# A change to a kernel

A Trainium2 kernel in raw Bass. Each change is traced through the code before it is run; then its result is given, and at the end why.

## The inputs

From the reference program:

~~~python
D_MODEL = 1024
BATCH = 1
SEQ = 512
DEPTH = 1
MIX_WIDTH = D_MODEL
A_HEADS = 4
A_WIDTH = MIX_WIDTH // 2
A_HEAD_DIM = A_WIDTH // A_HEADS
CHUNK = 128
B_WIDTH = MIX_WIDTH - A_WIDTH
CONV_WIDTH = 3
IN_WIDTH = 2 * A_WIDTH + 3 * B_WIDTH
MEM_LEN = 256
X_HEADS = 4
X_HEAD_DIM = D_MODEL // X_HEADS
PEER_HEADS = 8
N_KEYS = 128
N_EXPERTS = N_KEYS * N_KEYS
PEER_TOPK = 16
D_KEY = 256
HALF_KEY = D_KEY // 2
PEER_BLOCK = 128
LN_EPS = 1e-5
DN_ALPHA = (2 * DEPTH) ** 0.25
DN_BETA = (8 * DEPTH) ** -0.25
kernel_name = "hybrid_sgu_shortconv_xattn_peer_deepnorm"
_drawn_inputs = setup_inputs
def setup_inputs(seed: int = 0) -> dict:
    key = jax.random.key(seed)
    ks = jax.random.split(key, 24)
    L, D = DEPTH, D_MODEL
    return {
        "x": _normal(ks[0], (BATCH, SEQ, D), 1.0),
        "mem": _normal(ks[1], (BATCH, MEM_LEN, D), 1.0),
        "w_in": _normal(ks[2], (L, D, IN_WIDTH), D ** -0.5),
        "b_in": _normal(ks[3], (L, IN_WIDTH), 0.02),
        "sgu_g": 1.0 + _normal(ks[4], (L, A_HEADS, A_HEAD_DIM), 0.02),
        "sgu_b": _normal(ks[5], (L, A_HEADS, A_HEAD_DIM), 0.02),
        "w_spatial": _normal(ks[6], (L, A_HEADS, CHUNK, CHUNK), CHUNK ** -0.5),
        "b_spatial": 1.0 + _normal(ks[7], (L, A_HEADS, CHUNK), 0.02),
        "conv_w": _normal(ks[8], (L, CONV_WIDTH, 1, B_WIDTH), CONV_WIDTH ** -0.5),
        "w_mix_out": _normal(ks[9], (L, MIX_WIDTH, D), MIX_WIDTH ** -0.5 * DN_BETA),
        "ln1_g": 1.0 + _normal(ks[10], (L, D), 0.02),
        "ln1_b": _normal(ks[11], (L, D), 0.02),
        "w_xq": _normal(ks[12], (L, D, D), D ** -0.5),
        "w_xkv": jnp.concatenate([_normal(ks[13], (L, D, D), D ** -0.5),
                                  _normal(ks[14], (L, D, D), D ** -0.5 * DN_BETA)], axis=-1),
        "w_xo": _normal(ks[15], (L, D, D), D ** -0.5 * DN_BETA),
        "ln2_g": 1.0 + _normal(ks[16], (L, D), 0.02),
        "ln2_b": _normal(ks[17], (L, D), 0.02),
        "w_pq": _normal(ks[18], (L, D, PEER_HEADS * D_KEY), D ** -0.5),
        "sub_keys": _normal(ks[19], (L, PEER_HEADS, 2, N_KEYS, HALF_KEY), HALF_KEY ** -0.5),
        "w_down": _normal(ks[20], (L, N_EXPERTS, D), D ** -0.5),
        "w_up": _normal(ks[21], (L, N_EXPERTS, D), DN_BETA),
        "ln3_g": 1.0 + _normal(ks[22], (L, D), 0.02),
        "ln3_b": _normal(ks[23], (L, D), 0.02),
    }
def setup_inputs(seed=0):
    import zlib
    import numpy as np
    out = dict(_drawn_inputs(seed))
    spreads = {}
    factors = {'sgu_g': 3.437, 'sgu_b': 3.823, 'b_spatial': 3.081, 'ln3_g': 2.823, 'ln3_b': 2.91}
    for name, (base, spread) in spreads.items():
        noise = np.random.default_rng([zlib.crc32(name.encode()), seed]).standard_normal(out[name].shape)
        drawn = base * np.exp(spread * noise) if base else spread * noise
        out[name] = __import__('jax').numpy.asarray(drawn.astype(out[name].dtype))
    for name, factor in factors.items():
        out[name] = (out[name] * factor).astype(out[name].dtype)
    return out
~~~

## The kernel

This version passes the check below. Parts that the changes do not touch are left out, as marked.

~~~python
# ... lines 1 to 6 stand in the diff
F16 = mybir.dt.float16
U32 = mybir.dt.uint32
ALU = mybir.AluOpType
ACT = mybir.ActivationFunctionType
AX = mybir.AxisListType
P = 128
D = 1024
S = 512
M = 256
KC = D // P
TB = S // P
# ... lines 18 to 21 left out
PH = 8
NK = 128
NS = 2 * PH
TOPK = 16
# ... lines 26 to 29 left out
U_K, U_VA, U_CONV, U_UA, U_MIX, U_V, U_XQ, U_XO, FRONT_UNITS = 0, 8, 12, 24, 28, 36, 44, 52, 60
LN1_ORDER = (2, 3, 0, 1)
RING = 4
class Count:
    def __init__(self, sem):
        self.sem, self.n = sem, 0
    def up(self, ins):
        ins.then_inc(self.sem, 1)
        self.n += 1
        return self.n
def held(eng, sem, value, passed):
    eng.wait_ge(sem, value)
    eng.sem_inc(passed, 1)
class Ring:
    def __init__(self, nc, ctx, name, t, units):
        self.nc, self.units, self.raw, self.w_hi, self.w_lo = nc, units, t["raw"], t["w_hi"], t["w_lo"]
        self.raw_full = [ctx.enter_context(nc.semaphore(f"{name}_raw_full{i}")) for i in range(RING)]
        self.hi_done = ctx.enter_context(nc.semaphore(f"{name}_hi_done"))
        self.split_done = ctx.enter_context(nc.semaphore(f"{name}_split_done"))
    def load_first(self, sp, s):
        sp.dma_start(self.raw[:, s, :], self.units[s]).then_inc(self.raw_full[s], 16)
    def high_first(self, act, s):
        act.wait_ge(self.raw_full[s], 16)
        self.nc.scalar.activation(self.w_hi[:, s, :], self.raw[:, s, :], ACT.Copy).then_inc(self.hi_done, 1)
    def low_first(self, pool, s):
        pool.wait_ge(self.hi_done, s + 1)
        self.nc.gpsimd.tensor_tensor(self.w_lo[:, s, :], self.raw[:, s, :], self.w_hi[:, s, :].bitcast(F32),
                                     ALU.subtract).then_inc(self.split_done, 1)
def front_block(nc, t, units, ring, next_ring):
    b_hi, b_lo, ps, ident = t["b_hi"], t["b_lo"], t["ps"], t["ident"]
    ctx = ExitStack()
    with ctx:
        def sb(name, shape, dt=F32):
            return ctx.enter_context(nc.sbuf_tensor(name, shape, dt))
        def sem(name):
            return ctx.enter_context(nc.semaphore(name))
        raw, w_hi, w_lo, raw_full, hi_done, split_done = (
# ... lines 67 to 102 left out
        unit_done = sem("unit_done")
# ... lines 104 to 120 left out
        dve_step = sem("dve_step")
        passed_pool = sem("passed_pool")
        block = ctx.enter_context(nc.Block())
        @block.sync
        def _(sp):
            sp.dma_start(kt[:], t["mem_t"]).then_inc(mem_full, 16)
            for u in range(RING):
                sp.dma_start(raw[:, u, :], units[u]).then_inc(raw_full[u], 16)
            sp.dma_start(xt_raw[:], t["x_t"]).then_inc(x_full, 16)
            with sp.Fori(1, FRONT_UNITS // RING) as r:
                for s in range(RING):
                    sp.wait_ge(split_done, RING * r + (s + 1 - RING))
                    sp.dma_start(raw[:, s, :], units[bass.ds(RING * r + s, 1)].rearrange("o p n -> (o p) n")
                                 ).then_inc(raw_full[s], 16)
            sp.wait_ge(x1_ready, TB)
            sp.dma_start(lng[:], t["ln2_g"].partition_broadcast(P)).then_inc(ln2_full, 16)
            sp.dma_start(lnb[:], t["ln2_b"].partition_broadcast(P)).then_inc(ln2_full, 16)
            for s in range(RING):
                sp.wait_ge(split_done, FRONT_UNITS + (s + 1 - RING))
                next_ring.load_first(sp, s)
            sp.wait_ge(x2_ready, TB)
            sp.dma_start(t["x2_d"].rearrange("b p d -> p b d"), xres[:]).then_inc(t["x2_stored"], 16)
        @block.gpsimd
        def _(pool):
            def split_low(r, s):
                u = RING * r + s
                held(pool, hi_done, u + 1, passed_pool)
                nc.gpsimd.tensor_tensor(w_lo[:, s, :], raw[:, s, :], w_hi[:, s, :].bitcast(F32),
                                        ALU.subtract).then_inc(split_done, 1)
            with pool.Fori(0, U_VA // RING) as r:
                for s in range(RING):
                    split_low(r, s)
            pool.wait_ge(par_full, 16 * 8)
            nc.gpsimd.affine_select(out=wst[:], in_=wst[:], pattern=[[0, AH], [1, P]], compare_op=ALU.is_ge,
                                    fill=0.0, base=0, channel_multiplier=-1).then_inc(ws_ready, 1)
            with pool.Fori(U_VA // RING, FRONT_UNITS // RING) as r:
                for s in range(RING):
                    split_low(r, s)
            for s in range(RING):
                pool.wait_ge(unit_done, FRONT_UNITS + (s + 1 - RING))
                next_ring.low_first(pool, s)
        @block.scalar
        def _(act):
            highs = iter(range(FRONT_UNITS))
            def high_parts(until):
                for u in highs:
                    s = u % RING
                    act.wait_ge(raw_full[s], 16 * (u // RING) + 16)
                    if u >= RING:
                        act.wait_ge(unit_done, u - RING + 1)
                    nc.scalar.activation(w_hi[:, s, :], raw[:, s, :], ACT.Copy).then_inc(hi_done, 1)
# ... lines 172 to 174 left out
            nc.scalar.activation(mem_t_hi, kt[:], ACT.Copy).then_inc(mem_hi, 1)
            high_parts(RING)
            act.wait_ge(x_full, 16)
            nc.scalar.activation(a_hi[:], xt_raw[:], ACT.Copy).then_inc(x_hi, 1)
# ... lines 179 to 196 left out
            for j in range(4):
                high_parts(U_CONV + 3 * (j + 1) + RING)
                act.wait_ge(z_read, 3 * j + 3)
                nc.scalar.activation(b_hi[:, 4 + j, :], y_t[:, j % 2, :], ACT.Copy).then_inc(yhi_done, 1)
            for j in range(4):
                high_parts(U_UA + j + 1 + RING)
                act.wait_ge(unit_done, U_UA + j + 1)
                nc.scalar.activation(u_t[:, j, :], ps[:, 4 + j, :], ACT.Gelu,
                                     bias=bcol[:, j:j + 1]).then_inc(u_ready, 1)
            for j in range(4):
                act.wait_ge(y_made, j + 1)
                nc.scalar.activation(b_hi[:, j, :], y_t[:, j % 2, :], ACT.Copy).then_inc(yhi_done, 1)
# ... lines 209 to 212 left out
            for b in range(TB):
                act.wait_ge(x1_tr, b + 1)
                nc.scalar.activation(a_hi[:, :, b * P:(b + 1) * P],
                                     ps[:, 2 * (b % 2):2 * (b % 2) + 2, :].rearrange("p a (c j) -> p (a c) j", j=P),
                                     ACT.Copy).then_inc(x1_hi, 1)
            for m in range(MB):
                nc.scalar.activation(v_hi[:, m, :], ps[:, 4 + 2 * m:6 + 2 * m, :], ACT.Copy).then_inc(vhi_done, 1)
            for e in range(KC):
                high_parts(U_XQ + e + 1 + RING)
                act.wait_ge(unit_done, U_XQ + e + 1)
                nc.scalar.activation(q_t[:, e, :], ps[:, e, :], ACT.Copy).then_inc(q_ready, 1)
# ... lines 224 to 255 left out
        def _(pe):
# ... lines 257 to 260 left out
            def by_token(u0, n, banks, x_hi_, x_lo_, order, first=0, part_ready=None, blockwise=False):
                for i in range(n):
# ... lines 263 to 267 left out
                    for b in order:
                        for h in range(2):
                            c, tk = slice(h * HALF, (h + 1) * HALF), slice(b * P, (b + 1) * P)
                            last = mm3(ps[:, banks + 2 * b + h, :], x_hi_[:, k, tk], x_lo_[:, k, tk],
# ... lines 272 to 275 left out
            def by_channel(u, bank, x_hi_, x_lo_, tokens=S):
                pe.wait_ge(split_done, u + 1)
                s = u % RING
                for k in range(KC):
                    c = slice(k * P, (k + 1) * P)
                    last = mm3(ps[:, bank, 0:tokens], w_hi[:, s, c], w_lo[:, s, c], x_hi_[:, k, :], x_lo_[:, k, :],
# ... lines 282 to 288 left out
            for u in range(4):
                pe.wait_ge(split_done, U_VA + u + 1)
                s = (U_VA + u) % RING
                for i in range(2):
                    k = 2 * u + i
                    c = slice(i * HALF, (i + 1) * HALF)
                    for b in range(TB):
                        tk = slice(b * P, (b + 1) * P)
                        last = mm3(ps[:, b, :], a_hi[:, k, tk], a_lo[:, k, tk], w_hi[:, s, c], w_lo[:, s, c],
# ... lines 298 to 306 left out
            for h in range(AH):
                for b in range(TB):
                    last = nc.tensor.matmul(ps[:, h, b * P:(b + 1) * P], tok[:, b, h * P:(h + 1) * P], wst[:, h, :],
# ... lines 310 to 320 left out
            for b in range(TB):
# ... lines 322 to 324 left out
                for e in range(KC):
                    last = nc.tensor.transpose(ps[:, 2 * (b % 2) + e // 4, (e % 4) * P:(e % 4 + 1) * P],
# ... lines 327 to 333 left out
            def scores(b):
                for h in range(XH):
                    for c in range(2):
                        last = nc.tensor.matmul(ps[:, 2 * b + h // 2, (h % 2) * M:(h % 2 + 1) * M],
                                                q_t[:, 2 * h + c, b * P:(b + 1) * P], kt[:, 2 * h + c, :],
                                                start=c == 0, stop=c == 1)
                last.then_inc(sc_done, 1)
            def turn_probs(b):
                pe.wait_ge(p_ready, b + 1)
                for h in range(XH):
                    for m in range(MB):
                        i = MB * h + m
                        last = nc.tensor.transpose(ps[:, 2 * b + i // 4, (i % 4) * P:(i % 4 + 1) * P],
# ... lines 347 to 357 left out
            for e in range(KC):
                for m in range(MB):
                    i = MB * (e // 2) + m
                    c = slice(e * P, (e + 1) * P)
                    last = mm3(ps[:, e, :], v_hi[:, m, c], v_lo[:, m, c], b_hi[:, i, :], b_lo[:, i, :],
# ... lines 363 to 366 left out
            for b in range(TB):
                pe.wait_ge(x2_ready, b + 1)
                for e in range(KC):
                    last = nc.tensor.transpose(ps[:, 2 * b + e // 4, (e % 4) * P:(e % 4 + 1) * P],
# ... lines 371 to 373 left out
        def _(dve):
            step, added = Count(dve_step), Count(res_added)
            def done():
                dve.wait_ge(dve_step, step.n)
# ... lines 378 to 419 left out
            def low_part(lo_, hi_, src, sem_):
                nc.vector.tensor_tensor(lo_, src, hi_.bitcast(F32), ALU.subtract).then_inc(sem_, 1)
# ... lines 422 to 426 left out
            for e in range(KC):
                dve.wait_ge(unit_done, U_K + e + 1)
                nc.vector.tensor_copy(kt[:, e, :], ps[:, e, 0:M]).then_inc(kt_done, 1)
            dve.wait_ge(par_full, 16 * 8)
            dve.wait_ge(unit_done, U_VA + 4)
# ... lines 432 to 457 left out
            for j in range(4):
                dve.wait_ge(unit_done, U_CONV + 3 * j + 1)
# ... lines 460 to 464 left out
                dve.wait_ge(unit_done, U_CONV + 3 * j + 2)
# ... lines 466 to 478 left out
                dve.wait_ge(unit_done, U_CONV + 3 * j + 3)
# ... lines 480 to 525 left out
            for b in range(TB):
# ... lines 527 to 529 left out
                for h in range(XH):
                    nc.vector.tensor_scalar(probs[:, b % 2, h, :], probs[:, b % 2, h, :], rs[:, b, h:h + 1], None,
                                            ALU.mult).then_inc(*((p_ready, 1) if h == XH - 1 else (dve_step, 1)))
# ... lines 533 to 547 left out
def top_subkeys(nc, k, step, done, s, scores):
    best, place, rest = k["best"], k["place"], k["rest"]
    for b in range(TB):
        step(nc.vector.max(best[:, s, b, 0:8], scores[:, b, :]))
    done()
    for b in range(TB):
        step(nc.vector.max_index(place[:, s, b, 0:8], best[:, s, b, 0:8], scores[:, b, :]))
        step(nc.vector.match_replace(rest[:, b, :], best[:, s, b, 0:8], scores[:, b, :], NEG))
    done()
    for b in range(TB):
        step(nc.vector.max(best[:, s, b, 8:16], rest[:, b, :]))
    done()
    for b in range(TB):
        step(nc.vector.max_index(place[:, s, b, 8:16], best[:, s, b, 8:16], rest[:, b, :]))
PAIRS = 64
PAIR_ROWS = ((0, 1, 16, 0), (1, 4, 8, 16), (4, 8, 4, 40), (8, 16, 1, 56))
def top_experts(nc, step, done, k, b, between):
# ... lines 565 to 568 left out
    shape = [P, PH, TOPK, TOPK]
# ... lines 570 to 591 left out
    nc.vector.tensor_tensor(k["ex"][:], top[:], top[:, :, 0:1].broadcast_to([P, PH, TOPK]),
                            ALU.subtract).then_inc(k["exp_in"], 1)
# ... lines 594 to 621 left out
    pk = [x.rearrange("p h (k i) -> p h k i", k=TOPK) for x in (whole0, whole1)]
    for side in range(2):
        step(nc.vector.tensor_tensor(pk[side], fif[:, side].unsqueeze(3).broadcast_to(shape),
                                     k["iota"][:, 0:TOPK].unsqueeze(1).unsqueeze(1).broadcast_to(shape), ALU.is_equal))
        between()
    done()
    for side in range(2):
        step(nc.vector.tensor_tensor(pk[side], pk[side], isd[:, :, side, :].unsqueeze(2).broadcast_to(shape), ALU.mult))
# ... lines 630 to 633 left out
    between()
    done()
def gates(nc, step, done, k, out):
    step(nc.vector.tensor_reduce(k["gsum"][:], k["ex"][:], AX.X, ALU.add))
    done()
# ... lines 639 to 778 stand in the diff
HK = PH * TOPK
TILES = NK
RT = 8
RJ = 2
HT = RT // 2
# ... lines 784 to 798 left out
PB = NK // PIECES
XB = 6
def down_tile(nc, t, ring, s):
    out, b_hi, b_lo = t["ps"][:, s, 0:DT], t["b_hi"], t["b_lo"]
    for c in range(KC):
        w = slice(c * P, (c + 1) * P)
        nc.tensor.matmul(out, ring.w_hi[:, s, w], b_hi[:, c, 0:DT], start=c == 0, stop=False)
        nc.tensor.matmul(out, ring.w_hi[:, s, w], b_lo[:, c, 0:DT], start=False, stop=False)
        last = nc.tensor.matmul(out, ring.w_lo[:, s, w], b_hi[:, c, 0:DT], start=False, stop=c == KC - 1)
    return last
CHOICE_DOTS = 10
BLOCK_DOTS = tuple(range(1, 17)) + (16,) + tuple(range(17, 31)) + (31, 31, 31)
def dot_steps():
    steps = []
    for b in range(DB):
        steps += [LEAD + BLOCK_TILES * b + i for i in BLOCK_DOTS]
# ... lines 815 to 821 stand in the diff
        def sb(name, shape, dt=F32):
            return ctx.enter_context(nc.sbuf_tensor(name, shape, dt))
        def sem(name):
            return ctx.enter_context(nc.semaphore(name))
        raw, w_hi, w_lo, raw_full, hi_done, split_done = (
            ring.raw, ring.w_hi, ring.w_lo, ring.raw_full, ring.hi_done, ring.split_done)
        act_t = sb("act_t", [P, ACTS, DT])
        gmat = sb("gmat", [P, NK, P])
        c0 = sb("c0", [P, PH, TOPK * TOPK])
# ... lines 831 to 834 left out
        gparts = sb("gparts", [P, 3, PH, TOPK])
        c1 = gb[:].rearrange("p q i g n j -> p (q i g n j)").bitcast(F32).rearrange("p (h i) -> p h i", h=PH)
        fi = eq_b[:].rearrange("p g n j -> p (g n j)").bitcast(U32)[:, 0:2 * HK].rearrange(
            "p (s h i) -> p s h i", s=2, h=PH)
        k = {"v16": t["v16"], "i16": t["i16"], "c0": c0[:], "c1": c1, "top": sb("top", [P, PH, TOPK]),
             "flat": sb("flat", [P, PH, TOPK], U32), "fi": fi,
# ... lines 841 to 856 left out
        flat_g = gmat[:].rearrange("p b j -> p (b j)")
# ... lines 858 to 862 left out
        tile_done = t["down_done"]
# ... lines 864 to 867 left out
        const_full, xb_ready = sem("const_full"), sem("xb_ready")
# ... lines 869 to 875 left out
        gate_full = [sem(f"gate_full{i}") for i in range(2)]
        h_ready, h_hi_done, h_split = sem("h_ready"), sem("h_hi_done"), sem("h_split")
        coef_done, x2_full, ln_full = sem("coef_done"), sem("x2_full"), sem("ln3_full")
        xb_full = sem("xb_full")
# ... lines 880 to 885 stand in the diff
        gathers = [max(LEAD, dots[m - ROWS] + (2 if dots[m] < tail else 1)) if m >= ROWS else LEAD for m in range(HK)]
# ... lines 887 to 892 stand in the diff
                sp.dma_start(raw[:, u % W4, :], src).then_inc(raw_full[u % W4], 16)
            def load_act(j):
                if j >= HS:
                    sp.wait_ge(h_split, j - HS + 1)
                sp.wait_ge(act_stored[j % ACTS], 16 * (j // ACTS) + 16)
                sp.dma_start(h_t[:, j % HS, :], t["act_d"][j]).then_inc(act_full[j % HS], 16)
            def load_gates(g):
                if g >= 2:
                    sp.wait_ge(h_ready, 2 * GG * (g - 1))
                sp.dma_start(gate_u[g % 2], t["gate_d"][:, :, g * GG * P:(g + 1) * GG * P].rearrange(
                    "b a (u j) -> a b u j", u=GG)).then_inc(gate_full[g % 2], 16)
            sp.dma_start(k["iota"][:], t["iota"].partition_broadcast(P)).then_inc(const_full, 16)
            sp.dma_start(xb_in, t["x2_d"][GB].rearrange("p (c j) -> p c j", c=KC)).then_inc(xb_full, 16)
            for u in range(TILES):
                sp.wait_ge(gelu_done, u + 1)
                sp.dma_start(t["act_d"][u], act_t[:, u % ACTS, :]).then_inc(act_stored[u % ACTS], 16)
                load(u + 2 * W4)
                if u == TILES - 24:
                    sp.wait_ge(picks_ready, DB)
                    sp.wait_ge(gate_stored, 16 * PIECES * KEPT)
                    load_gates(0)
                    load_gates(1)
                    for j in range(HS):
                        load_act(j)
            for j in range(HS, 2 * W4):
                load_act(j)
            load_gates(2)
            for j in range(TILES - 2 * W4):
                load(TILES + j + 2 * W4)
                load_act(j + 2 * W4)
                if j % GG == GG - 1 and j // GG + 3 < TILES // GG:
                    load_gates(j // GG + 3)
                if j == TILES - 16:
                    sp.wait_ge(h_ready, 2 * late_tiles)
                    sp.dma_start(xres[:, 0:DB, :], t["x2_d"][0:DB].rearrange("b p d -> p b d")).then_inc(x2_full, 16)
                    sp.dma_start(lng, t["ln3_g"].partition_broadcast(P)).then_inc(ln_full, 16)
                    sp.dma_start(lnb, t["ln3_b"].partition_broadcast(P)).then_inc(ln_full, 16)
            for b in range(TB):
                sp.wait_ge(res_ready, b + 1)
                sp.dma_start(out[0, b * P:(b + 1) * P, :], xres[:, b, :]).then_inc(out_done, 16)
# ... lines 933 to 938 stand in the diff
                nc.gpsimd.tensor_tensor(w_lo[:, s, :], raw[:, s, :], w_hi[:, s, :].bitcast(F32),
                                        ALU.subtract).then_inc(split_done, 1)
            def gather(r):
                j, m = r % ROWS, r % HK
                if r >= ROWS:
                    pool.wait_ge(row_free, r - ROWS + 1)
                nc.gpsimd.indirect_dma_start(rows[:, j, :], None, t["w_down"] if r < HK else t["w_up"],
                                             bass.IndirectOffsetOnAxis(ap=expert[:, m:m + 1], axis=0)
                                             ).then_inc(row_full[j], 16)
            for u in range(TILES):
                if 0 < u < SPLIT_TILE:
                    split_low(u + W4 - 1)
                if u == LEAD:
                    pool.wait_ge(experts_ready, 1)
                for m in range(HK):
                    if min(gathers[m], TILES - 1) == u:
                        gather(m)
            for j in range(TILES):
                if j == 0:
                    for m in range(ROWS - 1):
                        gather(HK + m)
                if j + ROWS - 1 < HK:
# ... lines 961 to 966 stand in the diff
                nc.scalar.activation(w_hi[:, u % W4, :], raw[:, u % W4, :], ACT.Copy).then_inc(hi_done, 1)
            def gelu(u):
                act.wait_ge(tile_done, u + 1)
                if u >= ACTS:
# ... lines 971 to 975 left out
            def gate_out(b, rho):
                for i in range(2):
                    act.wait_ge(half_done, halves * b + 2 * rho + i + 1)
                    c = slice(RT * rho + HT * i, RT * rho + HT * i + HT)
                    nc.scalar.activation(gmat[:, :, c].rearrange("p b j -> p j b"),
                                         ps[:, 4 + i, :].rearrange("p (j b) -> p j b", j=HT),
                                         ACT.Copy).then_inc(half_free, 1)
# ... lines 983 to 987 left out
            def h_high(j):
# ... lines 989 to 991 left out
                nc.scalar.activation(h_slot(b_hi, j % W4), h_t[:, j % HS, :].rearrange("p (b j) -> p b j", b=DB),
                                     ACT.Copy).then_inc(h_hi_done, 1)
            for u in range(TILES):
                gelu(u)
                high_part(u + W4)
                b, i = divmod(u - LEAD, BLOCK_TILES)
                if u == W4 - 1:
                    act.wait_ge(xb_full, 16)
                    nc.scalar.activation(xb.rearrange("p i (c j) -> p (i c) j", j=P), xb_in, ACT.Copy
                                         ).then_inc(xb_ready, 1)
                if u == EXP_TILE - 1:
                    exponent(1)
                if u >= LEAD and b < DB and i == EXP_TILE:
                    exponent(b + 2)
                if u >= LEAD and b < DB and i >= CHOICE_TILES:
# ... lines 1007 to 1018 left out
            for j in range(TILES):
                if j + 3 < TILES:
                    h_high(j + 3)
                if j + W4 < TILES:
                    high_part(TILES + j + W4)
            act.wait_ge(var_ready, 1)
# ... lines 1025 to 1030 stand in the diff
                    pe.wait_ge(half_free, halves * b)
                for i, src in enumerate((k["ab"][:, 0], k["ab"][:, 1], gparts[:, 1], gparts[:, 2])):
                    last = nc.tensor.transpose(ps[:, 4, i * P:(i + 1) * P], src.rearrange("p h k -> p (h k)"), ident[:])
                last.then_inc(picks_turned, 1)
            def gate_round(b, rho):
                q = rho % 2
                pe.wait_ge(gb_ready, ROUNDS * b + rho + 1)
                for i in range(2):
# ... lines 1039 to 1041 left out
                    for n in range(HT):
                        o = ps[:, 4 + i, n * P:(n + 1) * P]
                        g, j = divmod(HT * i + n, RJ)
                        nc.tensor.matmul(o, eq_a[:, q, g, :, j], gb[:, q, 0, g, :, j], start=True, stop=False,
                                         skip_group_check=True)
                        last = nc.tensor.matmul(o, eq_a[:, q, g, :, j], gb[:, q, 1, g, :, j], start=False, stop=True,
                                                skip_group_check=True)
                    last.then_inc(half_done, 1)
            for u in range(W4, TILES):
# ... lines 1051 to 1053 left out
                pe.wait_ge(split_done, u + 1)
                pe.wait_ge(gelu_done, u - W4 + 1)
                down_tile(nc, t, ring, u % W4).then_inc(tile_done, 1)
# ... lines 1057 to 1059 left out
            for j in range(TILES):
                s = (TILES + j) % W4
                pe.wait_ge(split_done, TILES + j + 1)
# ... lines 1063 to 1065 left out
                hh, hl = h_slot(b_hi, j % W4), h_slot(b_lo, j % W4)
                for b in range(DB):
                    for h in range(2):
                        c = slice(h * HALF, (h + 1) * HALF)
                        o = ps[:, 2 * b + h, :]
                        nc.tensor.matmul(o, hh[:, b, :], w_hi[:, s, c], start=j == 0, stop=False)
                        nc.tensor.matmul(o, hh[:, b, :], w_lo[:, s, c], start=False, stop=False)
                        last = nc.tensor.matmul(o, hl[:, b, :], w_hi[:, s, c], start=False, stop=j == TILES - 1)
                    if j == TILES - 1 and b < DB - 1:
                        last.then_inc(block_done, 1)
# ... lines 1076 to 1081 stand in the diff
                dve.wait_ge(dve_step, step_count.n)
            def dot(m):
                j = m % ROWS
                dve.wait_ge(row_full[j], 16 * (m // ROWS) + 16)
                row = rows[:, j, :].rearrange("p (i c) -> p i c", i=2)
# ... lines 1087 to 1102 left out
            def low(j):
                dve.wait_ge(h_hi_done, j + 1)
                nc.vector.tensor_tensor(h_slot(b_lo, j % W4), h_t[:, j % HS, :].rearrange("p (b j) -> p b j", b=DB),
                                        h_slot(b_hi, j % W4).bitcast(F32), ALU.subtract).then_inc(h_split, 1)
            def split_low(u):
                s = u % W4
                dve.wait_ge(hi_done, u + 1)
                nc.vector.tensor_tensor(w_lo[:, s, :], raw[:, s, :], w_hi[:, s, :].bitcast(F32),
                                        ALU.subtract).then_inc(split_done, 1)
# ... lines 1112 to 1118 left out
            def split_low(u):
                s = u % W4
                dve.wait_ge(hi_done, u + 1)
                nc.vector.tensor_tensor(w_lo[:, s, :], raw[:, s, :], w_hi[:, s, :].bitcast(F32),
                                        ALU.subtract).then_inc(split_done, 1)
# ... lines 1124 to 1136 left out
            for b in range(DB):
                if b:
                    dve.wait_ge(half_done, halves * b)
                first = made[0]
# ... lines 1141 to 1150 left out
                nc.vector.tensor_tensor(gparts[:, 2], gparts[:, 0], gparts[:, 1], ALU.subtract).then_inc(picks_ready, 1)
# ... lines 1152 to 1174 left out
            for u in range(tail, TILES):
# ... lines 1176 to 1180 left out
                if u == SPLIT_TILE:
                    dve.wait_ge(split_done, SPLIT_TILE + W4 - 1)
# ... lines 1183 to 1246 left out
def build(nc, ins, out):
    ctx = ExitStack()
    with ctx:
        def sb(name, shape, dt=F32):
            return ctx.enter_context(nc.sbuf_tensor(name, shape, dt))
        t = dict(ins)
# ... lines 1253 to 1256 left out
        t["expert"], t["gate"], t["dn"] = sb("expert", [P, HK], U32), sb("gate", [P, PH, TOPK]), sb("dn", [P, HK])
        t["ps"] = ctx.enter_context(nc.psum_tensor("ps", [P, 8, HALF], F32))
        t["raw"], t["w_hi"], t["w_lo"] = (sb("raw", [P, RING, D]), sb("w_hi", [P, RING, D], F32R),
                                          sb("w_lo", [P, RING, D], F32R))
        t["x2_stored"], t["down_done"] = (ctx.enter_context(nc.semaphore(name)) for name in ("x2_stored", "down_done"))
        rings = [Ring(nc, ctx, name, t, units) for name, units in (
            ("front", ins["units"]), ("query", ins["units"][FRONT_UNITS:]), ("down", ins["down_t"]))]
        t["v16"] = sb("v16", [P, TB, NS, TOPK])
        t["i16"] = sb("i16", [P, TB, NS, TOPK])
# ... lines 1266 to 1273 stand in the diff
    c = np.ascontiguousarray
    def by_rows(w):
        return w.reshape(-1, P, D)
    def by_columns(w):
        return w.reshape(KC, P, -1, P).transpose(2, 1, 0, 3).reshape(-1, P, D)
# ... lines 1279 to 1284 left out
    units = np.concatenate([by_columns(w_xkv[0][:, :D]), va, conv, by_columns(w[:, :a]), mix[KC // 2:], mix[:KC // 2],
                            by_rows(w_xkv[0][:, D:]), by_columns(w_xq[0]), by_rows(w_xo[0]), by_columns(w_pq[0])])
    return {
        "units": units,
        "mem_t": c(mem[0].T.reshape(KC, P, M).transpose(1, 0, 2)),
        "x_t": c(x[0].T.reshape(KC, P, S).transpose(1, 0, 2)),
# ... lines 1291 to 1304 left out
def kernel(**inputs):
# ... lines 1306 to 1310 left out
    ins = {k[3:]: nc.dram_tensor(k, v.shape, mybir.dt.from_np(v.dtype), kind="ExternalInput").ap()
# ... lines 1312 to 1316 left out
~~~

## The check

Each version is built for the chip and then run in the instruction-level simulator with its race detector on. The run must end, and the outputs must be finite and agree with the reference within bounds. A version can fail by a data race, a semaphore race, a deadlock, NaN or inf, wrong values, a read of memory that it has not written, or a refusal by the build. The simulator fills memory that was never written with NaN and refuses most reads of bytes that still belong to an earlier tile.

## Change 1, to the kernel above

~~~diff
--- before.py
+++ after.py
@@ -1,6 +1,7 @@
 import concourse.bass as bass
 from concourse import mybir
 from contextlib import ExitStack
+from itertools import accumulate
 F32 = mybir.dt.float32
 F32R = mybir.dt.float32r
 BF16 = mybir.dt.bfloat16
@@ -639,140 +640,133 @@
     step(nc.vector.reciprocal(k["gsum"][:], k["gsum"][:]))
     done()
     step(nc.vector.tensor_tensor(out, k["ex"][:], k["gsum"][:].unsqueeze(2).broadcast_to([P, PH, TOPK]), ALU.mult))
-def scores_block(nc, t, units, ring, next_ring):
+def score_parts(nc, ctx, t, units, ring, next_ring, room):
     b_hi, b_lo, ps = t["b_hi"], t["b_lo"], t["ps"]
-    ctx = ExitStack()
-    with ctx:
-        def sb(name, shape, dt=F32):
-            return ctx.enter_context(nc.sbuf_tensor(name, shape, dt))
-        def sem(name):
-            return ctx.enter_context(nc.semaphore(name))
-        raw, w_hi, w_lo, raw_full, hi_done, split_done = (
-            ring.raw, ring.w_hi, ring.w_lo, ring.raw_full, ring.hi_done, ring.split_done)
-        sc = sb("sc", [P, RING, TB, NK])
-        k = {"best": sb("best", [P, RING, TB, TOPK]), "place": sb("place", [P, RING, TB, TOPK], U32),
-             "rest": sb("rest", [P, TB, NK])}
-        skt = sb("skt", [P, NS, NK])
-        qs = sb("qs", [P, RING, S])
-        skt_full = sem("skt_full")
-        unit_done = sem("unit2_done")
-        qs_ready, ss_done, sc_ready = sem("qs_ready"), sem("ss_done"), sem("sc_ready")
-        passed_pool, passed_dve = sem("passed_pool2"), sem("passed_dve2")
-        dve_step = sem("dve2_step")
-        rounds = NS // RING
-        block = ctx.enter_context(nc.Block())
-        @block.sync
-        def _(sp):
-            sp.wait_ge(t["x2_stored"], 16)
-            sp.dma_start(skt[:], t["skt"]).then_inc(skt_full, 16)
-            with sp.Fori(1, rounds) as r:
-                for s in range(RING):
-                    sp.wait_ge(split_done, RING * r + (s + 1 - RING))
-                    sp.dma_start(raw[:, s, :], units[bass.ds(RING * r + s, 1)].rearrange("o p n -> (o p) n")
-                                 ).then_inc(raw_full[s], 16)
+    def sem(name):
+        return ctx.enter_context(nc.semaphore(name))
+    raw, w_hi, w_lo, raw_full, hi_done, split_done = (
+        ring.raw, ring.w_hi, ring.w_lo, ring.raw_full, ring.hi_done, ring.split_done)
+    sizes = (RING * S, NS * NK, RING * S, TB * NK, RING * TB * TOPK, RING * TB * TOPK)
+    ends = list(accumulate(sizes))
+    sc, skt, qs, rest, best, place = (room[:, e - n:e] for n, e in zip(sizes, ends))
+    sc = sc.rearrange("p (r b n) -> p r b n", r=RING, b=TB)
+    skt, qs = skt.rearrange("p (u n) -> p u n", u=NS), qs.rearrange("p (r n) -> p r n", r=RING)
+    best, place = (x.rearrange("p (r b i) -> p r b i", r=RING, b=TB) for x in (best, place.bitcast(U32)))
+    k = {"best": best, "place": place, "rest": rest.rearrange("p (b n) -> p b n", b=TB)}
+    skt_full = sem("skt_full")
+    unit_done = sem("unit2_done")
+    qs_ready, ss_done, sc_ready = sem("qs_ready"), sem("ss_done"), sem("sc_ready")
+    passed_pool, passed_dve = sem("passed_pool2"), sem("passed_dve2")
+    dve_step = sem("dve2_step")
+    rounds = NS // RING
+    def scores_sp(sp):
+        sp.wait_ge(t["x2_stored"], 16)
+        sp.dma_start(skt, t["skt"]).then_inc(skt_full, 16)
+        with sp.Fori(1, rounds) as r:
             for s in range(RING):
-                sp.wait_ge(split_done, NS + (s + 1 - RING))
-                next_ring.load_first(sp, s)
+                sp.wait_ge(split_done, RING * r + (s + 1 - RING))
+                sp.dma_start(raw[:, s, :], units[bass.ds(RING * r + s, 1)].rearrange("o p n -> (o p) n")
+                             ).then_inc(raw_full[s], 16)
+        for s in range(RING):
+            sp.wait_ge(split_done, NS + (s + 1 - RING))
+            next_ring.load_first(sp, s)
+        for s in range(RING):
+            sp.wait_ge(next_ring.split_done, s + 1)
+            sp.dma_start(raw[:, s, :], next_ring.units[RING + s]).then_inc(next_ring.raw_full[s], 16)
+    def scores_pool(pool):
+        def split_low(r, s):
+            u = RING * r + s
+            held(pool, hi_done, u + 1, passed_pool)
+            nc.gpsimd.tensor_tensor(w_lo[:, s, :], raw[:, s, :], w_hi[:, s, :].bitcast(F32),
+                                    ALU.subtract).then_inc(split_done, 1)
+        with pool.Fori(1, rounds) as r:
             for s in range(RING):
-                sp.wait_ge(next_ring.split_done, s + 1)
-                sp.dma_start(raw[:, s, :], next_ring.units[RING + s]).then_inc(next_ring.raw_full[s], 16)
-        @block.gpsimd
-        def _(pool):
-            def split_low(r, s):
-                u = RING * r + s
-                held(pool, hi_done, u + 1, passed_pool)
-                nc.gpsimd.tensor_tensor(w_lo[:, s, :], raw[:, s, :], w_hi[:, s, :].bitcast(F32),
-                                        ALU.subtract).then_inc(split_done, 1)
-            with pool.Fori(1, rounds) as r:
-                for s in range(RING):
-                    split_low(r, s)
+                split_low(r, s)
+        for s in range(RING):
+            pool.wait_ge(unit_done, NS + (s + 1 - RING))
+            next_ring.low_first(pool, s)
+    def scores_pe(pe):
+        def queries(r, s):
+            u = RING * r + s
+            pe.wait_ge(split_done, u + 1)
+            for k in range(KC):
+                c = slice(k * P, (k + 1) * P)
+                nc.tensor.matmul(ps[:, s, :], w_hi[:, s, c], b_hi[:, k, :], start=k == 0, stop=False)
+                nc.tensor.matmul(ps[:, s, :], w_hi[:, s, c], b_lo[:, k, :], start=False, stop=False)
+                last = nc.tensor.matmul(ps[:, s, :], w_lo[:, s, c], b_hi[:, k, :], start=False, stop=k == KC - 1)
+            last.then_inc(unit_done, 1)
+        def scores(r, s, first=False):
+            u = RING * r + s
+            pe.wait_ge(qs_ready, u + 1)
+            if not first:
+                pe.wait_ge(sc_ready, u - (RING - 1))
+            for b in range(TB):
+                last = nc.tensor.matmul(ps[:, 4 + s, b * P:(b + 1) * P], qs[:, s, b * P:(b + 1) * P],
+                                        skt[:, bass.ds(u, 1), :].rearrange("p o n -> p (o n)"),
+                                        start=True, stop=True, skip_group_check=True)
+            last.then_inc(ss_done, 1)
+        queries(0, 0)
+        pe.wait_ge(skt_full, 16)
+        for s in range(1, RING):
+            queries(0, s)
+            scores(0, s - 1, first=True)
+        queries(1, 0)
+        scores(0, RING - 1, first=True)
+        for s in range(1, RING):
+            queries(1, s)
+            scores(1, s - 1)
+        with pe.Fori(2, rounds) as r:
             for s in range(RING):
-                pool.wait_ge(unit_done, NS + (s + 1 - RING))
-                next_ring.low_first(pool, s)
-        @block.tensor
-        def _(pe):
-            def queries(r, s):
-                u = RING * r + s
-                pe.wait_ge(split_done, u + 1)
-                for k in range(KC):
-                    c = slice(k * P, (k + 1) * P)
-                    nc.tensor.matmul(ps[:, s, :], w_hi[:, s, c], b_hi[:, k, :], start=k == 0, stop=False)
-                    nc.tensor.matmul(ps[:, s, :], w_hi[:, s, c], b_lo[:, k, :], start=False, stop=False)
-                    last = nc.tensor.matmul(ps[:, s, :], w_lo[:, s, c], b_hi[:, k, :], start=False, stop=k == KC - 1)
-                last.then_inc(unit_done, 1)
-            def scores(r, s, first=False):
-                u = RING * r + s
-                pe.wait_ge(qs_ready, u + 1)
-                if not first:
-                    pe.wait_ge(sc_ready, u - (RING - 1))
-                for b in range(TB):
-                    last = nc.tensor.matmul(ps[:, 4 + s, b * P:(b + 1) * P], qs[:, s, b * P:(b + 1) * P],
-                                            skt[:, bass.ds(u, 1), :].rearrange("p o n -> p (o n)"),
-                                            start=True, stop=True, skip_group_check=True)
-                last.then_inc(ss_done, 1)
-            queries(0, 0)
-            pe.wait_ge(skt_full, 16)
-            for s in range(1, RING):
-                queries(0, s)
-                scores(0, s - 1, first=True)
-            queries(1, 0)
-            scores(0, RING - 1, first=True)
-            for s in range(1, RING):
-                queries(1, s)
-                scores(1, s - 1)
-            with pe.Fori(2, rounds) as r:
-                for s in range(RING):
-                    queries(r, s)
-                    scores(r if s else r - 1, (s - 1) % RING)
-            scores(rounds - 1, RING - 1)
+                queries(r, s)
+                scores(r if s else r - 1, (s - 1) % RING)
+        scores(rounds - 1, RING - 1)
+        for s in range(RING):
+            pe.wait_ge(next_ring.split_done, s + 1)
+            pe.wait_ge(qs_ready, NS + (s + 1 - RING))
+            down_tile(nc, t, next_ring, s).then_inc(t["down_done"], 1)
+    def scores_act(act):
+        def high_part(r, s):
+            u = RING * r + s
+            act.wait_ge(raw_full[s], 16 * r + 16)
+            act.wait_ge(unit_done, u - (RING - 1))
+            nc.scalar.activation(w_hi[:, s, :], raw[:, s, :], ACT.Copy).then_inc(hi_done, 1)
+        def queries_out(r, s, first):
+            u = RING * r + s
+            act.wait_ge(unit_done, u + 1)
+            if not first:
+                act.wait_ge(ss_done, u - (RING - 1))
+            nc.scalar.activation(qs[:, s, :], ps[:, s, :], ACT.Copy).then_inc(qs_ready, 1)
+        for s in range(RING):
+            high_part(1, s)
+            queries_out(0, s, True)
+        with act.Fori(1, rounds - 1) as r:
             for s in range(RING):
-                pe.wait_ge(next_ring.split_done, s + 1)
-                pe.wait_ge(qs_ready, NS + (s + 1 - RING))
-                down_tile(nc, t, next_ring, s).then_inc(t["down_done"], 1)
-        @block.scalar
-        def _(act):
-            def high_part(r, s):
-                u = RING * r + s
-                act.wait_ge(raw_full[s], 16 * r + 16)
-                act.wait_ge(unit_done, u - (RING - 1))
-                nc.scalar.activation(w_hi[:, s, :], raw[:, s, :], ACT.Copy).then_inc(hi_done, 1)
-            def queries_out(r, s, first):
-                u = RING * r + s
-                act.wait_ge(unit_done, u + 1)
-                if not first:
-                    act.wait_ge(ss_done, u - (RING - 1))
-                nc.scalar.activation(qs[:, s, :], ps[:, s, :], ACT.Copy).then_inc(qs_ready, 1)
+                high_part(r + 1, s)
+                queries_out(r, s, False)
+        for s in range(RING):
+            queries_out(rounds - 1, s, False)
+            next_ring.high_first(act, s)
+    def scores_dve(dve):
+        steps = Count(dve_step)
+        def done():
+            dve.wait_ge(dve_step, steps.n)
+        with dve.Fori(0, rounds) as r:
+            dve.sem_clear(dve_step)
+            steps.n = 0
             for s in range(RING):
-                high_part(1, s)
-                queries_out(0, s, True)
-            with act.Fori(1, rounds - 1) as r:
-                for s in range(RING):
-                    high_part(r + 1, s)
-                    queries_out(r, s, False)
-            for s in range(RING):
-                queries_out(rounds - 1, s, False)
-                next_ring.high_first(act, s)
-        @block.vector
-        def _(dve):
-            steps = Count(dve_step)
-            def done():
-                dve.wait_ge(dve_step, steps.n)
-            with dve.Fori(0, rounds) as r:
-                dve.sem_clear(dve_step)
-                steps.n = 0
-                for s in range(RING):
-                    dve.wait_ge(ss_done, RING * r + (s + 1))
-                    nc.vector.tensor_copy(sc[:, s], ps[:, 4 + s, :].rearrange("p (b n) -> p b n", b=TB)
-                                          ).then_inc(sc_ready, 1)
-                    held(dve, sc_ready, RING * r + (s + 1), passed_dve)
-                    top_subkeys(nc, k, steps.up, done, s, sc[:, s])
-                    done()
-                    unit = bass.ds(RING * r + s, 1)
-                    steps.up(nc.vector.tensor_copy(t["v16"][:, :, unit, :].rearrange("p b o n -> p b (o n)"),
-                                                   k["best"][:, s]))
-                    steps.up(nc.vector.tensor_copy(t["i16"][:, :, unit, :].rearrange("p b o n -> p b (o n)"),
-                                                   k["place"][:, s]))
-                done()
+                dve.wait_ge(ss_done, RING * r + (s + 1))
+                nc.vector.tensor_copy(sc[:, s], ps[:, 4 + s, :].rearrange("p (b n) -> p b n", b=TB)
+                                      ).then_inc(sc_ready, 1)
+                held(dve, sc_ready, RING * r + (s + 1), passed_dve)
+                top_subkeys(nc, k, steps.up, done, s, sc[:, s])
+                done()
+                unit = bass.ds(RING * r + s, 1)
+                steps.up(nc.vector.tensor_copy(t["v16"][:, :, unit, :].rearrange("p b o n -> p b (o n)"),
+                                               k["best"][:, s]))
+                steps.up(nc.vector.tensor_copy(t["i16"][:, :, unit, :].rearrange("p b o n -> p b (o n)"),
+                                               k["place"][:, s]))
+            done()
+    return scores_sp, scores_pool, scores_pe, scores_act, scores_dve
 DB = TB - 1
 DT = DB * P
 GB = TB - 1
@@ -815,7 +809,7 @@
     first = LEAD + BLOCK_TILES * DB
     left = HK - len(steps)
     return steps + [first + i * (TILES - first) // left for i in range(left)]
-def peer_block(nc, t, out, ring):
+def peer_block(nc, t, units, out, query_ring, ring):
     b_hi, b_lo, ps, ident = t["b_hi"], t["b_lo"], t["ps"], t["ident"]
     ctx = ExitStack()
     with ctx:
@@ -880,6 +874,8 @@
         block_done, res_added = sem("block4_done"), sem("res4_added")
         var_ready, sd_ready, res_ready, out_done = sem("var4_ready"), sem("sd4_ready"), sem("res_ready"), sem("out_done")
         dve_step = sem("dve3_step")
+        scores_sp, scores_pool, scores_pe, scores_act, scores_dve = score_parts(
+            nc, ctx, t, units, query_ring, ring, flat_g[:, 0:8192])
         block = ctx.enter_context(nc.Block())
         dots = dot_steps()
         tail = LEAD + BLOCK_TILES * DB
@@ -887,6 +883,7 @@
         halves = 2 * ROUNDS
         @block.sync
         def _(sp):
+            scores_sp(sp)
             def load(u):
                 sp.wait_ge(split_done, u - W4 + 1)
                 src = t["down_t"][u] if u < TILES else t["up_t"][u - TILES]
@@ -933,6 +930,7 @@
             sp.wait_ge(out_done, 16 * TB)
         @block.gpsimd
         def _(pool):
+            scores_pool(pool)
             def split_low(u):
                 s = u % W4
                 pool.wait_ge(hi_done, u + 1)
@@ -961,6 +959,7 @@
                     gather(HK + ROWS - 1 + j)
         @block.scalar
         def _(act):
+            scores_act(act)
             def high_part(u):
                 act.wait_ge(raw_full[u % W4], 16 * (u // W4) + 16)
                 act.wait_ge(tile_done, u - W4 + 1)
@@ -1025,6 +1024,7 @@
             nc.scalar.activation(sd[:], vc[:], ACT.Sqrt).then_inc(sd_ready, 1)
         @block.tensor
         def _(pe):
+            scores_pe(pe)
             def turn_picks(b):
                 pe.wait_ge(picks_ready, b + 1)
                 if b:
@@ -1076,6 +1076,7 @@
                 last.then_inc(tile_done, 1)
         @block.vector
         def _(dve):
+            scores_dve(dve)
             step_count = Count(dve_step)
             step = step_count.up
             def done():
@@ -1266,8 +1267,7 @@
         t["b_hi"] = sb("b_hi", [P, KC, S], F32R)
         t["b_lo"] = sb("b_lo", [P, KC, S], F32R)
         front_block(nc, t, ins["units"], rings[0], rings[1])
-        scores_block(nc, t, ins["units"][FRONT_UNITS:], rings[1], rings[2])
-        peer_block(nc, t, out, rings[2])
+        peer_block(nc, t, ins["units"][FRONT_UNITS:], out, rings[1], rings[2])
 def layout(x, mem, w_in, b_in, sgu_g, sgu_b, w_spatial, b_spatial, conv_w, w_mix_out, ln1_g, ln1_b, w_xq, w_xkv,
            w_xo, ln2_g, ln2_b, w_pq, sub_keys, w_down, w_up, ln3_g, ln3_b):
     import numpy as np
~~~

### Trace

1. The diff, in order.
 - Import: `accumulate` is added.
 - `scores_block` becomes `score_parts`. The tensors `sc`, `skt`, `qs`, `rest`, `best` and `place` become views of `room`. Semaphores keep their names. The five engine bodies become functions, with PSUM banks 0..3 (`ps[:, s, :]`) for queries and 4..7 (`ps[:, 4 + s, ...]`) for scores. Its `nc.Block()` is gone.
 - `peer_block` gains `units` and `query_ring`, and calls `score_parts` with `flat_g[:, 0:8192]`, a view of `gmat`.
 - Each of the peer's engine bodies starts with its scores function.
 - `build` drops the `scores_block` call.

2. Does `room` hold the six views? The sizes are 4*512 = 2048, 16*128 = 2048, 2048, 4*128 = 512, 4*4*16 = 256 and 256. The ends are 2048, 4096, 6144, 6656, 6912 and 7168. `gmat` has 128*128 = 16384 elements a partition, so 7168 fits inside 8192 and no two views overlap. SBUF does not grow in the peer block, since the views reuse `gmat`.

3. Operands and names. `gmat` is F32 like the old tensors, so the matmuls on `qs` and `skt` keep their dtype. `place.bitcast(U32)` keeps 4-byte elements. `flat_g` is assigned before the call. `k` in `score_parts` is its own dictionary, and the loop `for k in range(KC)` is local to `queries`. `skt[:, bass.ds(u, 1), :]` indexes a view just as `units[bass.ds(...)]` does. Every view keeps its partitions in dim 0, with free steps inside its row. Nothing is refused here.

4. The removed block also removed the join of all engines between scores and peer. What now orders the two phases is only each queue plus semaphores. Last trips of the scores phase:
 - PE: `scores(3, 3)` waits `sc_ready >= 15 - 3 = 12` and `qs_ready >= 16`, then writes bank 7. It then runs four `down_tile`s, waiting on `next_ring.split_done` 1..4 and `qs_ready` 13..16.
 - ACT: ends after `queries_out(3, 3)` and `next_ring.high_first(act, 3)`.
 - Pool: waits `unit_done` 13..16 and increments `next_ring.split_done`.
 - SP: waits `next_ring.split_done` up to 4.
 - DVE: for units 12..15, waits `ss_done` 13..16, copies banks 4..7 and increments `sc_ready` to 16.
 No other engine waits for `sc_ready` above 12. Thus PE, ACT, Pool and SP may all enter the peer phase while DVE still has units 12..15 to copy and rank.

5. Can `gmat` be overwritten while DVE still uses `sc`, `best` and `rest`? `gate_out` on ACT waits `half_done`, incremented by PE after `gb_ready`. The matching builder on DVE stands after `scores_dve(dve)`, whose every round ends in `done()`. PE's own reads of `qs` and `skt` are complete when `ss_done` reaches 16, which DVE has waited for. That chain covers `gate_out`. The later gate and activation loads on SP stand behind `picks_ready`. Other views of `flat_g` are in left-out lines 858 to 862, `xb_in` possibly among them; its address cannot be checked.

6. Are `v16` and `i16` complete before use? The last copies increment `dve_step`, and the final `done()` waits the full count before the peer part of DVE begins. `sem_clear(dve_step)` follows the previous round's `done()`, and the peer part counts on another semaphore, `dve3_step`. No semaphore race there.

7. Banks 0..3. Peer `down_tile` of tile 4 writes bank 0 after `gelu_done >= 1`. ACT's gelu comes after its copies `queries_out`, and `down_tile` 0 waited `qs_ready >= 13`. Banks 4 and 5: `turn_picks` and `gate_round` wait `picks_ready` and `gb_ready`, both from DVE after its last score copy. These close.

8. Banks 6 and 7. Who touches them in the peer phase? The constant `XB = 6` stands beside the peer constants. ACT does, at `u == W4 - 1`:
 `nc.scalar.activation(xb.rearrange("p i (c j) -> p (i c) j", j=P), xb_in, ACT.Copy)`.
 `xb` has dims p, i, (c j) and takes the 1024 elements of `xb_in`, and `dot` splits a 1024-element row as `"p (i c) -> p i c", i=2`. That is two rows of 512, exactly two PSUM banks. The assignment of `xb` is left out, but name, constant and shape fit `ps[:, XB:XB + 2, :]`, banks 6 and 7, and the other peer uses printed occupy 0..5.

9. What precedes that ACT write? W4 is taken as 4, matching RING in the shared ring. `gelu(0)` to `gelu(3)` wait `tile_done` 1..4. `down_done` reaches 4 by PE's four `down_tile`s in `scores_pe`, which wait no DVE value above `sc_ready >= 12`. `high_part(4)` to `high_part(6)` wait `raw_full` and `tile_done` 1..3; the raw loads come from `scores_sp`, behind Pool's splits. `xb_full` comes from SP's load, issued after `scores_sp` and the `iota` load with no DVE wait. `act_stored`, if waited at all, is raised by SP after `gelu_done`. DVE's own `split_low` belongs to later tiles. No link reaches `sc_ready` 15 or 16.

10. The accesses are therefore: DVE reads bank 6 for unit 14 (`ps[:, 4 + 2, :]`) and bank 7 for unit 15, while ACT writes both. PE's writes are ordered before ACT by its in-order matmuls and `tile_done`. DVE's reads are not ordered. Each DVE unit has twenty ranking instructions with `done()` waits between them, so DVE may well lag. The Trainium skill's PSUM page states that ScalarE and VectorE on one bank and quadrant at once is a collision. Even apart in time, `sc` for units 14 and 15 could be filled from x2 data. Formerly the end of the scores block ordered them.

11. Deadlock? DVE's scores loop needs only `ss_done`, and PE needs `sc_ready` 12, which DVE gives freely. SP's peer loads follow Pool's and PE's progress. No cycle appears.

12. Weighing: space, names, `gate_out`'s use of `gmat` and banks 0..5 are closed. The unordered pair is DVE's last score copies from banks 6 and 7 against ACT's `xb` copy, which a happens-before detector would report on any schedule. The remaining doubt is the unseen address of `xb`. The forecast is a data race.

Verdict before the run: it fails with a data race (chance of passing: 14 in 100).

### Result

The version failed with a data race.

~~~text
PsumBankConflict: PSUM bank conflict (core 0): Activation WRITE(ps) and the earlier DVE READ(ps) both use PSUM bank 6, partitions 0-31, and nothing orders them: the earlier instruction is DVE instruction #552 and engine Activation is only synchronized with DVE instructions through #483.
Prior Instruction I-14379 : DVE TensorCopy wait:S[ss_done]>=R[DVE_tmp_14376] out=[dt.float32@gmat_set+1024:[[16384, 128], [1, 512]]] in=[dt.float32@ps_set+3072:[[4096, 128], [1, 512]]]  update:S[sc_ready]++1
Current Instruction I-5296 : ACT Activation wait:S[xb_full]>=16 out=[dt.float32@ps_set+3072:[[4096, 128], [1, 1024]]] in=[dt.float32@b_hi_set+384:[[4096, 128], [512, 8], [1, 128]], 0, 1, 0] func=ActivationFunctionType.Copy  update:S[xb_ready]++1
~~~

## Trying a fix

Steps 8 to 10 found this: Activation I-5296 writes from `ps_set+3072`, bank 6, still read by DVE #552 (I-14379), while Activation knows DVE only through #483. One wait for `sc_ready` at `NS` closing `scores_act` covers both banks and every later Activation write.

~~~diff
--- before.py
+++ after.py
@@ -747,4 +747,5 @@
             queries_out(rounds - 1, s, False)
             next_ring.high_first(act, s)
+        act.wait_ge(sc_ready, NS)
     def scores_dve(dve):
         steps = Count(dve_step)
~~~

`sc_ready` rises once per unit, so 16 means that DVE has finished its reads of banks 6 and 7. No cycle arises: PE needs only `qs_ready` up to 16 and the high parts, all issued before the new wait, and DVE needs only `ss_done`. No increment of `sc_ready` is left uncounted. A second overlap through an unprinted view of `flat_g` or another missing join could still show, but the printed chains look closed, so a pass is likely. Chance of passing: 86 in 100.

The patched version passed the check.

The run confirms that the wait removes the conflict and brings no deadlock or second fault in the simulator; the patched version was not run on a chip. It cures the race with more order than needed: `gelu(0)` to `gelu(3)` and `high_part(4)` to `high_part(7)` no longer overlap DVE's last score copies. Waiting just before the `xb` copy would keep that. The forecast's "PE needs only" omits `sc_ready` up to 12 and the `split_done` waits.

## Why change 1 failed

The deciding rule, in the message and in the Trainium skill's PSUM page, is that two engines on one bank and quadrant must be ordered. Before the change, the end of `scores_block`'s own `nc.Block()` ordered DVE's score copies before the `xb` write. The fault is real on a chip too: overlap raises `PSUM_COLLISION` and spoils data, and an early `xb` write would put x2 into `sc`.

The trace in hindsight. Steps 8 to 10 decided it, after step 4 found that no other engine waits for `sc_ready` above 12. One count is short, as a list of what precedes the `xb` copy. Step 9: "`high_part(4)` to `high_part(6)` wait `raw_full` and `tile_done` 1..3". `high_part(u + W4)` stands before the `xb` copy, so 4 to 7 run, with `tile_done` 1..4; still no DVE link.

Step 8 inferred the address of `xb` from left-out lines, and step 9 assumed W4 = 4; the message confirms bank 6 for the address. Step 5 left the place of `xb_in` open; the message puts it in `b_hi`, at element 384, outside `gmat`. The simulator pass of the patched version supports the `gmat` reuse closed in step 5.

To carry over. When two blocks are merged into one, list for each engine the last accesses of the first part. For each access of the second part to the same bytes where one of the two writes, by another engine or (two TensorE matmuls or transposes apart) by the same one, or by another engine to the same PSUM bank and quadrant, find a wait or a chain of waits that reaches the count of that last access; for a pair on one engine an explicit drain serves too. Here PE's wait reached only 12 of 16.
